# A change to a kernel

A Trainium2 kernel in raw Bass. Each change is traced through the code before it is run; then its result is given, and at the end why.

## The inputs

From the reference program:

~~~python
D_MODEL = 1024
BATCH = 1
SEQ = 1024
DEPTH = 2
N_MIXERS = 2
FOX_HEADS = 16
FOX_HEAD_DIM = D_MODEL // FOX_HEADS
Q_BLOCK = 128
SSM_D_INNER = 2 * D_MODEL
SSM_HEAD_DIM = 64
SSM_HEADS = SSM_D_INNER // SSM_HEAD_DIM
SSM_GROUPS = 8
SSM_HEADS_PER_GROUP = SSM_HEADS // SSM_GROUPS
SSM_STATE = 128
SSM_CONV = 4
SSM_CHUNK = 128
SSM_CONV_DIM = SSM_D_INNER + 2 * SSM_GROUPS * SSM_STATE
SSM_IN_DIM = SSM_D_INNER + SSM_CONV_DIM + SSM_HEADS
D_FF = 4 * D_MODEL
LN_EPS = 1e-5
RMS_EPS = 1e-5
kernel_name = 'hybrid_fox_ssd_sqrelu_deepnorm_adaln'
_drawn_inputs = setup_inputs
def setup_inputs(seed: int = 0) -> dict:
    key = jax.random.key(seed)
    ks = jax.random.split(key, 24)
    n_a = (DEPTH + 1) // 2
    n_b = DEPTH // 2
    beta = (8.0 * DEPTH) ** -0.25
    f32 = jnp.float32
    def nrm(k, shape, fan_in, s=1.0):
        return jax.random.normal(k, shape, f32) * (s * fan_in ** -0.5)
    def small(k, shape, s=0.02):
        return jax.random.normal(k, shape, f32) * s
    dt0 = jnp.exp(jax.random.uniform(ks[17], (n_b, SSM_HEADS), f32, np.log(1e-3), np.log(1e-1)))
    dt_bias = dt0 + jnp.log(-jnp.expm1(-dt0))
    a_log = jnp.log(jax.random.uniform(ks[18], (n_b, SSM_HEADS), f32, 1.0, 16.0))
    return {
        'x': jax.random.normal(ks[0], (BATCH, SEQ, D_MODEL), f32),
        'c': jax.random.normal(ks[1], (BATCH, D_MODEL), f32),
        'ada_w': nrm(ks[2], (DEPTH, D_MODEL, 6 * D_MODEL), D_MODEL, 0.1),
        'ada_b': small(ks[3], (DEPTH, 6 * D_MODEL), 0.01),
        'ln_mix_g': 1.0 + small(ks[4], (DEPTH, D_MODEL)),
        'ln_mix_b': small(ks[5], (DEPTH, D_MODEL)),
        'ln_mlp_g': 1.0 + small(ks[6], (DEPTH, D_MODEL)),
        'ln_mlp_b': small(ks[7], (DEPTH, D_MODEL)),
        'mlp_w1': nrm(ks[8], (DEPTH, D_MODEL, D_FF), D_MODEL),
        'mlp_w2': nrm(ks[9], (DEPTH, D_FF, D_MODEL), D_FF, beta),
        'fox_w_in': nrm(ks[10], (n_a, D_MODEL, 3 * D_MODEL + FOX_HEADS), D_MODEL),
        'fox_b_f': 2.0 + small(ks[11], (n_a, FOX_HEADS), 0.1),
        'fox_w_o': nrm(ks[12], (n_a, D_MODEL, D_MODEL), D_MODEL, beta),
        'ssm_w_in': nrm(ks[13], (n_b, D_MODEL, SSM_IN_DIM), D_MODEL),
        'ssm_conv_w': nrm(ks[14], (n_b, SSM_CONV, SSM_CONV_DIM), SSM_CONV),
        'ssm_conv_b': small(ks[15], (n_b, SSM_CONV_DIM)),
        'ssm_dt_bias': dt_bias,
        'ssm_a_log': a_log,
        'ssm_d': 1.0 + small(ks[16], (n_b, SSM_HEADS)),
        'ssm_norm_w': 1.0 + small(ks[19], (n_b, SSM_D_INNER)),
        'ssm_w_out': nrm(ks[20], (n_b, SSM_D_INNER, D_MODEL), SSM_D_INNER, beta),
    }
def setup_inputs(seed=0):
    import zlib
    import numpy as np
    out = dict(_drawn_inputs(seed))
    spreads = {}
    factors = {'ada_b': 3.74, 'fox_b_f': 5.192, 'ssm_conv_b': 5.975, 'ssm_d': 8.0, 'ssm_norm_w': 8.0}
    for name, (base, spread) in spreads.items():
        noise = np.random.default_rng([zlib.crc32(name.encode()), seed]).standard_normal(out[name].shape)
        drawn = base * np.exp(spread * noise) if base else spread * noise
        out[name] = __import__('jax').numpy.asarray(drawn.astype(out[name].dtype))
    for name, factor in factors.items():
        out[name] = (out[name] * factor).astype(out[name].dtype)
    return out
~~~

## The kernel

This version passes the check below. Parts that the changes do not touch are left out, as marked.

~~~python
import numpy as np
import concourse.bass as bass
from concourse import mybir
F32 = mybir.dt.float32
F32R = mybir.dt.float32r
ALU = mybir.AluOpType
ACT = mybir.ActivationFunctionType
AX = mybir.AxisListType
ds = bass.ds
P128 = 128
D = 1024
S = 1024
KT = D // P128
HALF = 512
# ... lines 15 to 17 left out
QB = S // P128
# ... lines 19 to 25 left out
ALPHA = (2.0 * 2) ** 0.25
# ... lines 27 to 30 left out
P_SSM = P_DT + 1
P_OUT = P_SSM + 6 * GROUPS
P_MLP1 = P_OUT + 2 * KT
P_END = P_MLP1 + 64
U_F = 8
U_FOX = U_F + 1
U_WO = U_FOX + 4 * PAIRS
U_OF_P = U_WO - P_WO
U_END = P_END + U_OF_P
# ... lines 40 to 42 left out
        self.sem, self.base, self.k = sem, 0, 0
# ... lines 44 to 58 left out
def build(nc, x, c, ada_w, ada_b, ln_mix_g, ln_mix_b, ln_mlp_g, ln_mlp_b, mlp_w1, mlp_w2,
# ... lines 60 to 69 left out
    UH, UL = keep("UH", [128, KT, S], F32R), keep("UL", [128, KT, S], F32R)
# ... lines 71 to 73 left out
    IDF, IDR = keep("IDF", [128, 128]), keep("IDR", [128, 128], F32R)
    ONESF = keep("ONESF", [128, 128])
# ... lines 76 to 79 left out
    COND = keep("COND", [128, 16])
    COLS = keep("COLS", [128, 4, 4, 8])
# ... lines 82 to 85 left out
    SMALL = keep("SMALL", [128, 16])
# ... lines 87 to 94 left out
    R = at("R", [128, KT, S], 64)
# ... lines 96 to 99 left out
    XIN = at("XIN", [128, KT, D], 0)
    ADA0 = at("ADA0", [128, KT, 2 * D], 32)
    RST = at("RST", [128, 2, S], 96)
    XU = at("XU", [128, 2, S], 32)
    VIN = at("VIN", [128, 3, 128], 104)
    QH, QL = at("QH", [128, 2, S], 32, F32R), at("QL", [128, 2, S], 40, F32R)
    KH, KL = at("KH", [128, 2, S], 48, F32R), at("KL", [128, 2, S], 56, F32R)
    VV = at("VV", [128, 2, QB, 2, 2, DH], 64, F32R)
    VT = at("VT", [128, S], 80)
    PE_ = at("PEXP", [128, S], 84)
    PN = at("PN", [128, 2, S], 88)
    PT = at("PT", [128, QB, 2, 128], 96, F32R)
    NCR = at("NCR", [128, S], 104, F32R)
    FZ, FM, FE, FU = (at(n, [128, S], 84 + 4 * i) for i, n in enumerate(("FZ", "FM", "FE", "FU")))
# ... lines 114 to 121 left out
    ES, MS, CS = at("ES", [128, HPG, 128], 64), at("MS", [128, HPG, 128], 66), at("CS", [128, HPG, 128], 68)
    XD, XE = at("XD", [128, 256], 70), at("XE", [128, 256], 71)
    BT = at("BT", [128, 128], 72)
    HS, HT = at("HS", [128, 256], 73), at("HT", [128, 256], 74)
    AROW = at("AROW", [128, S], 75, F32R)
    SEL = at("SEL", [128, 8, 128], 79, F32R)
    MASKS = at("MASKS", [128, HPG, 128], 83, F32R)
# ... lines 129 to 143 left out
    def pp(slot):
        return bank(2 * slot, 2)
    SEM = {}
    def sem(name):
        if name not in SEM:
            SEM[name] = nc.alloc_semaphore(name)
        return SEM[name]
    raw_in = [sem("raw_in0"), sem("raw_in1")]
    w_split = sem("w_split")
    pp_full = sem("pp_full")
    pp_free = sem("pp_free")
# ... lines 155 to 161 left out
    with nc.Block() as block:
        @block.sync
        def _(sp):
# ... lines 165 to 180 left out
            sp.dma_start(SMALL[96:128, 2:3], ssm_a_log.rearrange("a h -> h a")).then_inc(sem("small_in"), 16)
# ... lines 182 to 255 left out
        def _(pool):
# ... lines 257 to 264 left out
            do(pool.tensor_scalar(IDR[:], IDF[:], 1.0, 1.0, ALU.mult, ALU.mult))
# ... lines 266 to 275 left out
            def split(P, par, used):
                pool.wait_ge(raw_in[par], 16 * ((P - par) // 2 + 1) if isinstance(P, int) else used[1])
                if used[0] is not None:
                    pool.wait_ge(pp_full, used[0])
# ... lines 280 to 286 left out
            def ada(n, slot):
# ... lines 288 to 291 left out
                steps = [lambda: pool.tensor_tensor(v, v, cond, ALU.mult),
                         lambda: pool.tensor_tensor(v[:, 0:4], v[:, 0:4], v[:, 4:8], ALU.add),
                         lambda: pool.tensor_tensor(v[:, 0:2], v[:, 0:2], v[:, 2:4], ALU.add)]
# ... lines 295 to 297 left out
                pool.tensor_tensor(ADAACC[:, slot], v[:, 0], v[:, 1], ALU.add).then_inc(ada_done, 1)
# ... lines 299 to 302 left out
            panel(2, 0, U_F + 1)
# ... lines 304 to 311 left out
            pool.wait_ge(pp_full, U_WO - 1)
# ... lines 313 to 317 left out
            def panels(P0, P1, ada_too=False):
# ... lines 319 to 323 left out
            def low(n):
                for h in range(2):
                    v = slice(h * HALF, (h + 1) * HALF)
                    for k in range(KT):
                        pool.wait_ge(sem("uh"), 8 + 16 * n + 8 * h + k + 1)
                        pool.tensor_tensor(UL[:, k, v], U32[:, k % 2], UH[:, k, v].bitcast(F32), ALU.subtract).then_inc(sem("ul"), 1)
            panels(27, P_MLP0 + 2, True)
            low(0)
            panels(P_MLP0 + 2, P_MLP0 + 48, True)
            panels(P_MLP0 + 48, P_DT + 2)
# ... lines 334 to 352 left out
            panels(P_SSM + 3, P_OUT + 1)
# ... lines 354 to 359 left out
            for m in range(KT):
                if m < 6:
                    P = P_OUT + 2 + m
# ... lines 363 to 368 left out
            panels(P_OUT + 8, P_MLP1 + 2)
            low(2)
            panels(P_MLP1 + 2, P_END)
        @block.tensor
        def _(pe):
            def panel(slot, par, xh, xl, lo=0, hi=48, wait_k=None, wait_h=None):
                P_ = pp(slot)
                if wait_h is not None:
                    for h in range(2):
                        for k in range(KT):
                            wait_h(h, k)
                            v = slice(h * HALF, (h + 1) * HALF)
                            for j, (w, m) in enumerate(((WH, xh), (WH, xl), (WL, xh))):
                                mm = pe.matmul(P_[:, v], w[:, par, k, :], m[:, k, v], start=(k == 0 and j == 0),
                                               stop=(k == KT - 1 and j == 2))
                    return mm
                for n in range(lo, hi):
                    k, j = divmod(n, 6)
# ... lines 387 to 389 left out
                    mm = pe.matmul(P_[:, h * HALF:(h + 1) * HALF], w[:, par, k, :], v[:, k, h * HALF:(h + 1) * HALF],
                                   start=(k == 0 and j < 2), stop=(k == KT - 1 and j >= 4))
                return mm
            def begin(P, U, ahead=1):
                pe.wait_ge(w_split, P + 1)
                pe.wait_ge(pp_free, U + ahead)
            def two_panels(P, ul0):
                for k in range(2):
                    begin(P + k, P + k + U_OF_P)
                for h in range(2):
                    v = slice(h * HALF, (h + 1) * HALF)
                    for i in range(KT):
                        pe.wait_ge(sem("uh"), ul0 + 8 * h + i + 1)
                        for n, (w, m) in enumerate(((WH, UH), (WL, UH), (WH, UL))):
                            if n == 2:
                                pe.wait_ge(sem("ul"), ul0 + 8 * h + i + 1)
                            for k in range(2):
                                mm = pe.matmul(pp((P + k + U_OF_P) % 2)[:, v], w[:, (P + k) % 2, i, :], m[:, i, v],
                                               start=(i == 0 and n == 0), stop=(i == KT - 1 and n == 2))
                                if h == 1 and i == KT - 1 and n == 2:
                                    mm.then_inc(pp_full, 1)
# ... lines 411 to 416 left out
            for n, rows in enumerate((104, 112, 128)):
                mm = pe.transpose(bank(4)[:, 128 * n:128 * n + rows], VIN[0:rows, n, :], IDF[0:rows, 0:rows])
            mm.then_inc(sem("vec_ps"), 1)
            pe.wait_ge(sem("cond"), 1)
            for k in range(KT):
                pe.wait_ge(sem(f"ada0_{k}"), 16)
                for j in range(16):
                    mm = pe.matmul(bank(5)[:, j:j + 1], ADA0[:, k, j * 128:(j + 1) * 128], COND[:, k:k + 1],
                                   start=(k == 0 and j == 0), stop=(k == KT - 1), skip_group_check=True)
            mm.then_inc(sem("ada0_ps"), 1)
            pe.wait_ge(sem("xin0"), 16)
            pe.wait_ge(sem("xin1"), 16)
            for k in range(KT):
                pe.wait_ge(pp_free, k + 1)
                for t in range(QB):
                    mm = pe.transpose(pp(k % 2)[:, t * 128:(t + 1) * 128], XIN[:, t, k * 128:(k + 1) * 128], IDF[:])
                mm.then_inc(pp_full, 1)
            begin(0, U_F)
            panel(0, 0, UH, UL, wait_k=lambda k: pe.wait_ge(sem("ul"), k + 1)).then_inc(pp_full, 1)
            def fox(it, par, panels, attend):
                a = it - 1
                pb, ab = par, 1 - par
# ... lines 439 to 448 stand in the diff
                    if hi == 48:
                        mm.then_inc(pp_full, 1)
                        ada(3 * it + j, (par + j) % 2)
                def scores(t):
                    s, i = divmod(t, QB)
                    rows = slice(64 * s, 64 * s + 64)
                    n = 128 * (i + 1)
                    pe.wait_ge(sem("exp"), 16 * a + (t + 1))
                    for lo in range(0, n, HALF):
                        w = min(HALF, n - lo)
                        o = bank(2, 2)[:, lo:lo + w]
                        q, kk = slice(128 * i, 128 * i + 128), slice(lo, lo + w)
                        diag = lo + w == n
# ... lines 462 to 466 left out
                        mm = pe.matmul(o, ONES2[rows, :], NCR[rows, kk], start=False, stop=True)
                    mm.then_inc(sem("sc"), 1)
                def turn(t, b):
                    s, i = divmod(t, QB)
# ... lines 471 to 474 left out
                    for j in range(4 * b, min(4 * b + 4, i + 1)):
                        mm = pe.transpose(bank(4 + b)[:, 128 * (j % 4):128 * (j % 4) + 128], PN[:, t % 2, 128 * j:128 * j + 128], IDF[:])
                    mm.then_inc(sem("pt"), 1)
                def pv(t):
                    s, i = divmod(t, QB)
# ... lines 480 to 484 left out
                    for j in range(i + 1):
                        mm = pe.matmul(o, VV[:, ab, j, s].rearrange("p a d -> p (a d)"), PT[:, j].rearrange("p a q -> p (a q)"),
                                       start=(j == 0), stop=(j == i))
                    mm.then_inc(sem("pv"), 1)
                if attend:
                    pe.wait_ge(sem("ncr_in"), 32 * a + 32)
                    pe.wait_ge(pp_free, 4 * a + (U_FOX + 4))
                for t in range(18):
                    if attend:
                        if t < 16:
                            scores(t)
                        if t == 2:
                            pe.wait_ge(pp_free, 4 * a + (U_FOX + 6))
                        if t >= 2:
                            pv(t - 2)
                        if 1 <= t <= 16:
                            turn(t - 1, 0)
                    filler(2 * t)
# ... lines 503 to 513 stand in the diff
                for q, v in enumerate((TA, TB)):
                    for h in range(2):
                        mm = pe.matmul(bank(4 + 2 * q + h), ONESF[:], v[:, h * HALF:(h + 1) * HALF], start=True, stop=True)
                mm.then_inc(sem("stats"), 1)
            with pe.Fori(0, KT // 2) as r:
                for k in range(2):
                    P = P_WO + k
                    begin(2 * r + P, 2 * r + (P + U_OF_P), 1)
                    panel((P + U_OF_P) % 2, P % 2, UH, UL, wait_k=(lambda i: pe.wait_ge(sem("ulp"), i + 1)) if k == 0 else None).then_inc(pp_full, 1)
# ... lines 523 to 525 left out
            def mlp(layer, P0, ul0):
                def one(off, expr, k, xh, xl, ada_too, wait_k=None, wait_h=None):
                    P = P0 + off + k
                    begin(expr + P, expr + (P + U_OF_P), 1)
                    panel((P + U_OF_P) % 2, P % 2, xh, xl, wait_k=wait_k, wait_h=wait_h).then_inc(pp_full, 1)
# ... lines 531 to 556 left out
                second(False, 3)
            mlp(0, P_MLP0, 8)
            pe.wait_ge(ada_ev, ADA_JOBS + 2)
            stats(1)
            two_panels(P_DT, 24)
            def ssm(it, par, panels, scan):
# ... lines 563 to 571 stand in the diff
                            if 0 <= a_ < b_:
                                if a_ == 48 * k:
                                    begin(P_OUT + k, P_OUT + k + U_OF_P)
                                mm = panel((P_OUT + k + U_OF_P) % 2, (P_OUT + k) % 2, UH, UL, a_ - 48 * k, b_ - 48 * k,
                                           wait_k=(lambda t: pe.wait_ge(sem("ulp"), KT + t + 1)) if k == 0 else None)
                                if b_ == 48 * k + 48:
                                    mm.then_inc(pp_full, 1)
                        return
                    for j in range(0 if scan else 1, 6):
                        a, b = max(lo, 48 * j), min(hi, 48 * j + 48)
                        if a < b:
                            P = P_SSM + j
                            if a == 48 * j:
                                begin(6 * it + P, 6 * it + (P + U_OF_P), 1)
                            mm = panel((P + U_OF_P) % 2, P % 2, UH, UL, a - 48 * j, b - 48 * j)
                            if b == 48 * j + 48:
                                mm.then_inc(pp_full, 1)
                for cnk in range(QB):
                    if scan:
                        l = slice(128 * cnk, 128 * cnk + 128)
                        if cnk == 0:
# ... lines 593 to 596 left out
                        pe.wait_ge(sem("hs"), 8 * g + (cnk + 1))
                        for h in range(HPG):
                            pe.matmul(SG[:, 128 * h:128 * h + 128], SEL[:, h], AROW[:, l], start=(h == 0), stop=False, skip_group_check=True)
                        mm = pe.matmul(SG, IDR[:], MASKS[:].rearrange("p h n -> p (h n)"), start=False, stop=True, skip_group_check=True)
                        mm.then_inc(sem("sg"), 1)
                        for h in range(HPG):
                            mm = pe.matmul(EB[:, 128 * h:128 * h + 128], SEL[:, 4 + h], AROW[:, l], start=True, stop=True)
                        mm.then_inc(sem("eb"), 1)
                        pe.wait_ge(sem("ms"), 8 * g + (cnk + 1))
                        pe.transpose(TR[:, 0:128], xs[:, 0, l], IDF[:])
# ... lines 607 to 613 stand in the diff
                        for h in range(HPG):
                            o, t = YB[:, 128 * h:128 * h + 128], slice(128 * (h // 2), 128 * (h // 2) + 128)
                            pe.matmul(o, XD[:, t], MS[:, h], start=True, stop=False)
                            mm = pe.matmul(o, HS[:, t], CS[:, h], start=False, stop=True)
# ... lines 618 to 624 stand in the diff
                    for h in range(2):
                        mm = pe.matmul(bank(4 + h), ONESF[:], SQ2[:, h * HALF:(h + 1) * HALF], start=True, stop=True)
                    mm.then_inc(sem("rms"), 1)
                else:
                    pe.wait_ge(sem("dtrows"), 1)
                    for q, v in enumerate((DTT, ACS, DDE)):
                        for j in range(QB):
                            mm = pe.transpose(bank(4, 2)[:, 256 * q + 32 * j:256 * q + 32 * j + 32],
                                              v[96:128, 128 * j:128 * j + 128], IDF[96:128, 96:128])
                    mm.then_inc(sem("tab_ps"), 1)
            rounds(pe, ssm)
            for f, (xh, xl) in enumerate(((UH, UL), (HH, HL))):
                with pe.Fori(1 - f, KT // 2) as r:
                    for k in range(2):
                        P = P_OUT + 8 * f + k
                        begin(2 * r + P, 2 * r + (P + U_OF_P), 1)
                        panel((P + U_OF_P) % 2, P % 2, xh, xl,
                              wait_k=(lambda i: pe.wait_ge(sem("hlp"), i + 1)) if f == 1 and k == 0 else None).then_inc(pp_full, 1)
# ... lines 643 to 645 left out
            for t in range(QB):
                if t % 4 == 0:
                    pe.wait_ge(sem("rfin"), KT * (t // 4 + 1))
                pe.wait_ge(pp_free, U_END + t + 1)
                for k in range(KT):
                    mm = pe.transpose(pp((U_END + t) % 2)[:, k * 128:(k + 1) * 128], R[:, k, t * 128:(t + 1) * 128], IDF[:])
                mm.then_inc(pp_full, 1)
        def v_flat(ps):
            return ps.rearrange("p (b d) -> p b d", d=DH)
        def v_part(par, part):
            return VV[:, par].rearrange("p j s c d -> p (j s) c d")[:, :, part]
# ... lines 657 to 662 stand in the diff
            own = Count(sem("act_c"))
            def link(ins):
                own.inc(ins)
                act.wait_ge(own.sem, own.n)
            act.sem_inc(sem("exp"), 1)
            act.sem_inc(sem("pv_ev"), 1)
            act.sem_inc(sem("yout"), 32)
            act.wait_ge(sem("vecs"), 4)
            act.activation(COND[:, 8:16], COND[:, 8:16], ACT.Tanh).then_inc(sem("condt"), 1)
            act.wait_ge(sem("mod0"), 2)
            for k in range(KT):
                act.wait_ge(pp_full, k + 1)
                if k >= 2:
                    act.wait_ge(sem("ul"), k - 1)
# ... lines 677 to 685 stand in the diff
                act.wait_ge(sem("sp_m"), n + 1)
                act.activation(e[q96], m[q96], ACT.Exp, scale=-1.0).then_inc(sem("sp_e"), 1)
                act.wait_ge(sem("sp_u"), n + 1)
                link(act.activation(l[q96], u[q96], ACT.Ln))
                act.wait_ge(sem("sp_r"), n + 1)
                act.activation(u[q96], l[q96], ACT.Exp, scale=-1.0).then_inc(sem("sp_l"), 1)
            log1p_exp(0, FM, FE, FU, FL)
            act.wait_ge(sem("fcum"), 1)
            act.activation(FNH[q96], FC[q96], ACT.Copy).then_inc(sem("fnh"), 1)
# ... lines 695 to 700 left out
            def load_ncr(pair):
                for s in range(2):
                    src = CSCR[ds(2 * pair + s, 1)].rearrange("a b n -> (a b) n")
                    act.dma_start(NCR[64 * s:64 * s + 2, :].bitcast(F32), src).then_inc(sem("ncr_in"), 16)
            load_ncr(0)
            def fox(it, par, panels, attend):
# ... lines 707 to 715 stand in the diff
                        act.activation((QH, KH)[j][:, par], pp(0), ACT.Copy, scale=(DH ** -0.5, 1.0)[j]).then_inc(sem("qkvh"), 1)
                def hi(t, b):
                    nb = min(4, t % QB + 1 - 4 * b)
                    act.wait_ge(sem("pt"), 24 * a + (uses(t) + b + 1))
                    act.activation(PT[:, 4 * b:4 * b + nb, 0], bank(4 + b)[:, 0:128 * nb].rearrange("p (a b) -> p a b", b=128),
                                   ACT.Copy).then_inc(sem("pth"), 1)
                for t in range(18):
                    if attend:
                        if 1 <= t <= 16:
                            hi(t - 1, 0)
                        if t >= 2 and t % 2 == 1:
                            act.wait_ge(sem("pv"), 16 * a + (t - 1))
                            act.activation(OSUM[:].rearrange("p (b q) -> p b q", q=128),
                                           bank(6)[0:64].rearrange("p (b c q) -> p b c q", b=2, q=128)[:, :, 0],
                                           ACT.Copy).then_inc(sem("ocopy"), 1)
                        if t < 16:
                            n = 128 * (t % QB + 1)
                            act.wait_ge(sem("mx"), 16 * a + (t + 1))
                            act.wait_ge(sem("p"), 16 * a + (t + 1))
                            act.activation(PE_[:, 0:n], bank(2, 2)[:, 0:n], ACT.Exp, bias=NEGM[:, t % 2:t % 2 + 1],
                                           accum_out=RSUM[:, t % 2:t % 2 + 1]).then_inc(sem("exp"), 1)
                            if t == 15 and panels:
# ... lines 738 to 745 stand in the diff
                    act.dma_start(R[:, m], XSCR[n, m]).then_inc(sem(f"r_in{m}"), 16)
            def squares(n, U):
                for m in range(KT):
                    act.wait_ge(pp_free, U + m + 3)
                    if m == 0:
# ... lines 751 to 756 left out
            def result(t):
                act.wait_ge(pp_full, U_END + t + 1)
                if t >= 2:
                    act.wait_ge(outd[t % 2], 16 * (t // 2))
                act.activation(OST[:, t % 2], pp((U_END + t) % 2), ACT.Copy).then_inc(pp_free, 1)
                act.wait_ge(pp_free, U_END + t + 3)
                act.dma_start(out[0, 128 * t:128 * t + 128, :], OST[:, t % 2]).then_inc(outd[t % 2], 16)
            def norm(n, to_scratch=None, last=False):
                act.wait_ge(sem("stats"), n + 1)
                for h in range(2):
                    act.activation(LS[:, h * HALF:(h + 1) * HALF], bank(4 + h), ACT.Square, scale=1.0 / D).then_inc(sem("ls"), 1)
# ... lines 768 to 771 left out
                for h in range(2):
                    v = slice(h * HALF, (h + 1) * HALF)
                    act.activation(LA[:, v], LV[:, v], ACT.Exp, scale=-0.5).then_inc(sem("la"), 1)
                for h in range(2):
                    v = slice(h * HALF, (h + 1) * HALF)
                    for k in range(KT):
                        act.wait_ge(sem("xn"), 16 * n + 8 * h + k + 1)
                        if last:
                            if h == 1 and k % 2 == 0:
                                result(k // 2)
                            act.activation(R[:, k, v], R[:, k, v], ACT.Identity, bias=VEC2[:, 56 + k:57 + k],
                                           scale=VEC2[:, 40 + k:41 + k]).then_inc(sem("rfin"), 1)
# ... lines 784 to 786 left out
                        link(act.activation(U32[:, k % 2], R[:, k, v], ACT.Identity, bias=COLS[:, n, 1, k:k + 1],
                                            scale=COLS[:, n, 0, k:k + 1]))
                        act.activation(UH[:, k, v], U32[:, k % 2], ACT.Copy).then_inc(sem("uh"), 1)
# ... lines 790 to 801 left out
            def mlp_act(layer, U0):
                c0 = own.n
                with act.Fori(0, 4) as f:
                    with act.Fori(0, KT // 2) as r:
                        own.at(c0 + 8 * f + 2 * r)
                        for k in range(2):
                            U = 16 * f + 2 * r + (U0 + k)
                            T = (TA, TB)[k]
                            act.wait_ge(pp_full, U + 1)
                            act.wait_ge(pp_free, U + 2)
                            act.wait_ge(sem("hl"), 8 * f + 2 * r + (32 * layer + k + 1))
                            act.activation(T[:], pp((U0 + k) % 2), ACT.Relu).then_inc(pp_free, 1)
                            act.wait_ge(pp_free, U + 3)
                            link(act.activation(T[:], T[:], ACT.Square))
                            act.activation(HH[:, ds(2 * r + k, 1)], T[:].unsqueeze(1), ACT.Copy).then_inc(sem("hh"), 1)
# ... lines 817 to 820 left out
            def conv_in(it, j):
                U = 6 * it + (P_SSM + j + U_OF_P)
                act.wait_ge(pp_full, U + 1)
                act.wait_ge(pp_free, U + 2)
                act.wait_ge(sem("silu"), 6 * it + (j + 1))
                col = (it + 16, it + 24, 2 * it, 2 * it + 1)[j]
                act.activation(XP[:, 3:3 + S], pp((P_SSM + j + U_OF_P) % 2), ACT.Copy).then_inc(pp_free, 1)
                act.wait_ge(pp_free, U + 3)
                act.activation(CT[:], XP[:, 3:3 + S], ACT.Identity, bias=CBH[:, ds(col, 1)],
                               scale=VEC3[:, ds(col + 96, 1)]).then_inc(sem("ct"), 1)
            conv_in(0, 0)
            act.activation(SMALL[q96, 3:4], SMALL[q96, 2:3], ACT.Exp).then_inc(sem("alog"), 1)
            log1p_exp(1, DDE, DE, DU, DL)
            act.wait_ge(sem("acs"), 1)
            act.activation(EAC[q96], ACS[q96], ACT.Exp).then_inc(sem("eac"), 1)
            act.activation(DDE[q96], DDE[q96], ACT.Exp).then_inc(sem("dde"), 1)
            act.wait_ge(sem("eac"), 1)
            for n, src in enumerate((ACS, EAC)):
                act.activation(RWH[n][q96], src[q96], ACT.Copy).then_inc(sem("rwh"), 1)
            act.wait_ge(sem("rwl"), 2)
            act.wait_ge(sem("rwh"), 2)
            for n, t in enumerate((RWH[0], RWL[0], RWH[1], RWL[1])):
                act.dma_start(ASCR[n], t[q96].bitcast(F32)).then_inc(sem("ascr"), 16)
# ... lines 844 to 846 left out
            def ssm(it, par, panels, scan):
                g = it - 1
                gp = 1 - par
                def take(j):
                    if j < 4:
                        if not (j == 0 and not scan):
                            conv_in(it, j)
                        act.wait_ge(sem("conv"), 4 * it + (j + 1))
                        act.activation(TT[:], CT[:], ACT.Tanh).then_inc(sem("tt"), 1)
                    else:
                        ps = pp((P_SSM + j + U_OF_P) % 2)
                        act.wait_ge(pp_full, 6 * it + (P_SSM + j + U_OF_P + 1))
                        act.wait_ge(sem("silu"), 6 * it + (j + 1))
                        act.activation(CT[:], ps, ACT.Copy, scale=0.5).then_inc(sem("zh"), 1)
                        act.activation(TT[:], ps, ACT.Tanh, scale=0.5).then_inc(pp_free, 1)
                def rstd(g_):
# ... lines 863 to 865 left out
                    act.activation(RS2[:], RS2[:], ACT.Exp, scale=-0.5).then_inc(sem("rsa"), 1)
                if not panels:
# ... lines 868 to 872 left out
                for cnk in range(QB):
                    if scan:
                        act.wait_ge(sem("tr"), 8 * g + (cnk + 1))
                        act.activation(BT[:], bank(6)[:, 256:384], ACT.Copy).then_inc(sem("bt"), 1)
                        act.wait_ge(sem("seg"), 8 * g + (cnk + 1))
                        act.activation(ES[:], ES[:], ACT.Exp).then_inc(sem("es"), 1)
                        if cnk == 0 and not (isinstance(it, int) and it == 1):
                            rstd(it - 2)
                    if panels and cnk in EVICT:
                        take(EVICT[cnk])
                if scan and panels:
# ... lines 884 to 889 left out
                if panels:
                    take(5)
# ... lines 892 to 910 left out
            for t in range(4, QB):
                result(t)
            for q in outd:
                act.wait_ge(q, 8 * QB)
        @block.vector
        def _(dve):
# ... lines 917 to 920 left out
            dve.sem_inc(pp_free, 2)
# ... lines 922 to 927 left out
            dve.memset(SMALL[:], 0.0).then_inc(sem("small_z"), 1)
# ... lines 929 to 938 left out
            dve.scalar_tensor_tensor(out=COND[:, 0:8], in0=COND[:, 8:16], scalar=1.0, in1=COND[:, 0:8],
                                     op0=ALU.add, op1=ALU.mult).then_inc(sem("cond"), 1)
# ... lines 941 to 945 left out
            dve.tensor_tensor(MOD[:, 0:16], bank(5)[:, 0:16], VEC1[:, 0:16], ALU.add).then_inc(sem("mod0"), 1)
            dve.wait_ge(sem("mod0"), 1)
            dve.tensor_scalar(COLS[:, 3, 0], MOD[:, 8:16], 1.0, None, ALU.add).then_inc(sem("mod0"), 1)
            for k in range(KT):
                dve.wait_ge(sem("uh"), k + 1)
                dve.tensor_tensor(UL[:, k], XU[:, k % 2], UH[:, k].bitcast(F32), ALU.subtract).then_inc(sem("ul"), 1)
            q96 = slice(96, 128)
            def log1p_exp(n, z, m, e, u, l):
                dve.scalar_tensor_tensor(out=m[q96], in0=z[q96], scalar=-1.0, in1=z[q96], op0=ALU.mult, op1=ALU.max).then_inc(sem("sp_m"), 1)
                dve.wait_ge(sem("sp_e"), n + 1)
                dve.tensor_scalar(u[q96], e[q96], 1.0, None, ALU.add).then_inc(sem("sp_u"), 1)
                dve.wait_ge(sem("sp_u"), n + 1)
                dve.scalar_tensor_tensor(out=m[q96], in0=u[q96], scalar=-1.0, in1=e[q96], op0=ALU.add, op1=ALU.subtract).then_inc(sem("sp_r"), 1)
                dve.wait_ge(sem("sp_l"), n + 1)
                dve.wait_ge(sem("sp_r"), n + 1)
# ... lines 961 to 970 stand in the diff
            link(dve.memset(FM[q96], 1.0))
            dve.tensor_tensor_scan(FC[q96], FM[q96], FZ[q96], 0.0, ALU.mult, ALU.add).then_inc(sem("fcum"), 1)
            dve.wait_ge(sem("fnh"), 1)
            dve.tensor_tensor(FNL[q96], FC[q96], FNH[q96].bitcast(F32), ALU.subtract).then_inc(sem("fnl"), 1)
            def ada(n):
                dve.wait_ge(ada_ps, n + 1)
                dve.tensor_tensor(MOD[:, ds(n + 16, 1)], bank(7)[:, 0:1], VEC1[:, ds(n + 16, 1)], ALU.add).then_inc(ada_ev, 1)
            def fox(it, par, panels, attend):
# ... lines 979 to 984 stand in the diff
                                                 op0=ALU.mult, op1=ALU.subtract).then_inc(pp_free, 1)
                    elif j == 1:
                        dve.tensor_tensor(KL[:, par], pp(0), KH[:, par].bitcast(F32), ALU.subtract).then_inc(pp_free, 1)
                    else:
                        dve.tensor_tensor(v_part(par, 1), v_flat(pp(0)), v_part(par, 0).bitcast(F32), ALU.subtract).then_inc(pp_free, 1)
                    ada(3 * it + j)
                def lo(t, b):
                    nb = min(4, t % QB + 1 - 4 * b)
# ... lines 993 to 995 left out
                def output(t):
                    s, i = divmod(t, QB)
# ... lines 998 to 1001 left out
                    dve.tensor_tensor(tmp, tmp, o[0:64, :, 1], ALU.add).then_inc(sem("osum"), 1)
                    dve.wait_ge(sem("osum"), e + 1)
                    dve.tensor_tensor(tmp, tmp, o[64:128, :, 0], ALU.add).then_inc(sem("osum"), 1)
                    dve.wait_ge(sem("osum"), e + 2)
                    dst = Y0[64 * s:64 * s + 64, ds(a, 1), 128 * (i - 1):128 * (i + 1)].rearrange("p o (b q) -> p (o b) q", q=128)
                    dve.tensor_tensor(dst, tmp, o[64:128, :, 1], ALU.add).then_inc(sem("pv_ev"), 1)
                for t in range(18):
                    if attend:
                        n = 128 * (t % QB + 1)
# ... lines 1011 to 1014 left out
                        if 1 <= t <= 16:
                            lo(t - 1, 0)
                        if t >= 2 and t % 2 == 1:
                            output(t - 2)
                        if t < 16:
                            dve.wait_ge(sem("exp"), 16 * a + (t + 2))
                            dve.reciprocal(RINV[:, v], RSUM[:, v]).then_inc(sem("rinv"), 1)
                            dve.wait_ge(sem("rinv"), 16 * a + (t + 1))
# ... lines 1023 to 1030 stand in the diff
                g, b = VEC2[:, g_at:g_at + 8], VEC2[:, b_at:b_at + 8]
                link(dve.tensor_scalar(C[:, 3], MOD[:, sc_at:sc_at + 8], 1.0, None, ALU.add))
                link(dve.tensor_tensor(C[:, 0], C[:, 3], g, ALU.mult))
                link(dve.tensor_tensor(C[:, 1], C[:, 3], b, ALU.mult))
                link(dve.tensor_tensor(C[:, 1], C[:, 1], MOD[:, sh_at:sh_at + 8], ALU.add))
                link(dve.tensor_scalar(C[:, 2], g, ALPHA, None, ALU.mult))
                link(dve.tensor_scalar(C[:, 3], b, ALPHA, None, ALU.mult))
            def gate(n, at_):
                link(dve.tensor_scalar(G1[:, n], MOD[:, at_:at_ + 8], 1.0, None, ALU.add))
            def add_up(n, m, U, ada_n=None):
                dve.wait_ge(pp_full, U + 1)
                if n % 2 == 0:
                    dve.wait_ge(sem(f"r_in{m}"), 16 * (n // 2 + 1))
                dve.scalar_tensor_tensor(out=R[:, m], in0=pp(U % 2), scalar=G1[:, n, m:m + 1], in1=R[:, m],
                                         op0=ALU.mult, op1=ALU.add).then_inc(pp_free, 1)
                if ada_n is not None:
                    ada(ada_n)
                dve.wait_ge(pp_free, U + 3)
                if m == 1:
                    link(dve.tensor_tensor(TA[:], R[:, 0], R[:, 1], ALU.add))
                elif m > 1:
                    link(dve.tensor_tensor(TA[:], TA[:], R[:, m], ALU.add))
                if m > 0:
                    dve.wait_ge(sem("sqa"), 8 * n + m + 1)
                    dve.tensor_tensor(TB[:], TB[:], SQ[:], ALU.add).then_inc(sem("sqd"), 1)
                    dve.wait_ge(sem("sqd"), 7 * n + m)
            def norm(n, last=False):
                for h in range(2):
# ... lines 1059 to 1061 left out
                    dve.tensor_scalar(LV[:, v], LV[:, v], 0.0, EPS, ALU.max, ALU.add).then_inc(sem("lv"), 1)
# ... lines 1063 to 1065 left out
                for h in range(2):
# ... lines 1067 to 1069 left out
                    for k in range(KT):
                        link(dve.tensor_tensor(R[:, k, v], R[:, k, v], LA[:, v], ALU.mult))
                        dve.tensor_tensor(R[:, k, v], R[:, k, v], LB[:, v], ALU.add).then_inc(sem("xn"), 1)
                if last:
                    return
                for k in range(KT):
                    dve.wait_ge(sem("uh"), 8 + 16 * n + 8 + k + 1)
                    dve.tensor_scalar(R[:, k], R[:, k], COLS[:, n, 2, k:k + 1], COLS[:, n, 3, k:k + 1], ALU.mult, ALU.add).then_inc(sem("rp"), 1)
# ... lines 1078 to 1085 left out
            def mlp_dve(layer, U0, n):
# ... lines 1087 to 1095 left out
                with dve.Fori(0, 3) as f:
                    first(f, layer == 0)
                    with dve.Fori(0, KT // 2) as r:
                        for k in range(2):
                            U = 16 * f + 2 * r + (U0 + 8 + k)
                            dve.wait_ge(pp_full, U + 1)
                            dve.wait_ge(pp_free, U + 2)
                            dve.scalar_tensor_tensor(out=R[:, ds(2 * r + k, 1)], in0=pp((U0 + k) % 2).unsqueeze(1),
                                                     scalar=G1[:, n, ds(2 * r + k, 1)], in1=R[:, ds(2 * r + k, 1)],
                                                     op0=ALU.mult, op1=ALU.add).then_inc(pp_free, 1)
# ... lines 1106 to 1114 left out
                dve.wait_ge(pp_free, U0 + 56 + 2)
# ... lines 1116 to 1120 left out
            dve.wait_ge(pp_full, P_DT + U_OF_P + 1)
            dve.tensor_scalar(DZ[q96], pp((P_DT + U_OF_P) % 2)[q96], SMALL[q96, 1:2], None, ALU.add).then_inc(pp_free, 1)
            dve.wait_ge(pp_free, P_DT + U_OF_P + 3)
            log1p_exp(1, DZ, DDE, DE, DU, DL)
            dve.wait_ge(sem("xspill1"), 16 * KT)
            link(dve.scalar_tensor_tensor(out=DTT[q96], in0=DZ[q96], scalar=0.0, in1=DL[q96], op0=ALU.max, op1=ALU.add))
            dve.wait_ge(sem("alog"), 1)
            link(dve.tensor_scalar(SMALL[q96, 4:5], SMALL[q96, 3:4], -1.0, None, ALU.mult))
            link(dve.tensor_scalar(DZ[q96], DTT[q96], SMALL[q96, 4:5], None, ALU.mult))
            for j in range(QB):
                l = slice(128 * j, 128 * j + 128)
                scan_ = dve.tensor_tensor_scan(ACS[q96, l], ONESF[q96], DZ[q96, l], 0.0, ALU.mult, ALU.add)
            link(scan_)
            acs_c = ACS[q96].rearrange("p (c l) -> p c l", l=128)
            dve.tensor_tensor(DDE[q96].rearrange("p (c l) -> p c l", l=128), acs_c[:, :, 127:128].broadcast_to([32, QB, 128]),
                              acs_c, ALU.subtract).then_inc(sem("acs"), 1)
            for n, src in enumerate((ACS, EAC)):
                dve.wait_ge(sem("rwh"), n + 1)
                dve.tensor_tensor(RWL[n][q96], src[q96], RWH[n][q96].bitcast(F32), ALU.subtract).then_inc(sem("rwl"), 1)
            dve.wait_ge(sem("dde"), 1)
            dve.tensor_tensor(DDE[q96], DDE[q96], DTT[q96], ALU.mult).then_inc(sem("dtrows"), 1)
            link(dve.memset(HS[:], 0.0))
            def ssm(it, par, panels, scan):
# ... lines 1144 to 1146 left out
                SG, EB, TR, YB = bank(4), bank(5), bank(6), bank(7)
                def heads(v, n=128):
                    return v.rearrange("p (h n) -> p h n", n=n)
                def per_head(tab, cnk, n):
                    return tab[:, cnk, ds(4 * g, HPG)].unsqueeze(2).broadcast_to([128, HPG, n])
                def take(j):
                    if j < 4:
                        col = (it + 16, it + 24, 2 * it, 2 * it + 1)[j]
                        dve.wait_ge(sem("ct"), 4 * it + (j + 1))
                        for tap in (2, 1, 0):
                            ins = dve.scalar_tensor_tensor(out=CT[:], in0=XP[:, tap:tap + S], scalar=VEC3[:, ds(col + 32 * tap, 1)],
                                                           in1=CT[:], op0=ALU.mult, op1=ALU.add)
                            if tap:
                                ins.then_inc(sem("tap"), 1)
                                dve.wait_ge(sem("tap"), 8 * it + (2 * j + 3 - tap))
                        ins.then_inc(sem("conv"), 1)
                    if j >= 4:
                        if not (isinstance(it, int) and it == 0):
                            dve.wait_ge(sem("yout"), 32 * it)
                        dve.wait_ge(pp_free, 6 * it + (P_SSM + j + U_OF_P + 3))
                        silu(j, YR[:, par, j - 4])
                def silu(j, dst):
                    if j < 4:
                        dve.wait_ge(sem("tt"), 4 * it + (j + 1))
                    dve.scalar_tensor_tensor(out=dst, in0=TT[:], scalar=1.0, in1=CT[:], op0=ALU.add, op1=ALU.mult).then_inc(sem("silu"), 1)
                def silu_late(cnk):
                    if panels and cnk - 1 in EVICT and EVICT[cnk - 1] < 4:
                        j = EVICT[cnk - 1]
# ... lines 1175 to 1180 left out
                for cnk in range(QB):
                    if scan:
                        l = slice(128 * cnk, 128 * cnk + 128)
                        e = 8 * g + cnk
                        if cnk == 0:
# ... lines 1186 to 1188 left out
                        dve.tensor_tensor(ES[:], heads(SG), per_head(TAC, cnk, 128), ALU.subtract).then_inc(sem("seg"), 1)
                        silu_late(cnk)
                        dve.wait_ge(sem("bt"), e + 1)
                        dve.tensor_tensor(heads(XD[:], 64), heads(TR[:, 0:256], 64), per_head(TDT, cnk, 64), ALU.mult)
                        dve.tensor_tensor(heads(XE[:], 64), heads(TR[:, 0:256], 64), per_head(TDE, cnk, 64), ALU.mult)
# ... lines 1194 to 1198 left out
                        for h in range(HPG):
                            t, rows = h // 2, slice(64 * (h % 2), 64 * (h % 2) + 64)
                            ins = dve.scalar_tensor_tensor(out=XD[rows, 128 * t:128 * t + 128], in0=xs[rows, t, l],
                                                           scalar=DCOL[rows, ds(2 * g + t, 1)], in1=YB[rows, 128 * h:128 * h + 128],
                                                           op0=ALU.mult, op1=ALU.add)
# ... lines 1204 to 1206 left out
                        if cnk < QB - 1:
                            dve.tensor_tensor(heads(HT[:], 64), heads(HS[:], 64), heads(EB)[:, :, 127:128].broadcast_to([128, HPG, 64]),
                                              ALU.mult).then_inc(sem("ht"), 1)
                            dve.wait_ge(sem("ht"), 7 * g + (cnk + 1))
                            dve.wait_ge(sem("st"), 7 * g + (cnk + 1))
                            dve.tensor_tensor(HS[:], HT[:], SG[:, 0:256], ALU.add).then_inc(sem("hs"), 1)
# ... lines 1213 to 1221 left out
                if scan:
                    dve.wait_ge(sem("ysa"), 2 * g + 2)
                    dve.tensor_tensor(SQ2[:], SQ2[:], RS2[:], ALU.add).then_inc(sem("ysq"), 1)
                    dve.wait_ge(sem("rms"), g + 1)
                    dve.tensor_scalar(RS2[:], bank(4, 2), 1.0 / 256, EPS, ALU.mult, ALU.add).then_inc(sem("rms_ev"), 1)
# ... lines 1227 to 1235 left out
            for m in range(KT):
                U = P_OUT + m + U_OF_P
                dve.wait_ge(pp_full, U + 1)
                dve.wait_ge(sem(f"r_in{m}"), 32)
                dve.scalar_tensor_tensor(out=R[:, m], in0=pp(U % 2), scalar=G1[:, 2, m:m + 1], in1=R[:, m],
                                         op0=ALU.mult, op1=ALU.add).then_inc(pp_free, 1)
            dve.wait_ge(pp_free, P_OUT + KT + U_OF_P + 2)
# ... lines 1243 to 1265 left out
~~~

## The check

Each version is built for the chip and then run in the instruction-level simulator with its race detector on. The run must end, and the outputs must be finite and agree with the reference within bounds. A version can fail by a data race, a semaphore race, a deadlock, NaN or inf, wrong values, a read of memory that it has not written, or a refusal by the build. The simulator fills memory that was never written with NaN and refuses most reads of bytes that still belong to an earlier tile.

## Change 1, to the kernel above

~~~diff
--- before.py
+++ after.py
@@ -439,10 +439,15 @@
                 p0 = 1 + par
                 u0 = 4 * it + U_FOX
                 def filler(n):
-                    j, i = divmod(n, 12)
-                    if not panels or i == 11:
+                    j, i = divmod(n, 11)
+                    if panels and n == 33:
+                        pe.wait_ge(pp_free, u0 + (3 + 2))
+                        for b in range(QB):
+                            mm = pe.transpose(pp(0)[:, 128 * b:128 * b + 128], VT[:, 128 * b:128 * b + 128], IDF[:])
+                        mm.then_inc(pp_full, 1)
+                    if not panels or i == 10 or n >= 33:
                         return
-                    lo, hi = 48 * i // 11, 48 * (i + 1) // 11
+                    lo, hi = 48 * i // 10, 48 * (i + 1) // 10
                     if i == 0:
                         begin(3 * it + (P_FOX + j), u0 + j, 2)
                     mm = panel(0, (p0 + j) % 2, UH, UL, lo, hi)
@@ -503,11 +508,6 @@
                     if attend and 1 <= t <= 16 and (t - 1) % QB >= 4:
                         turn(t - 1, 1)
                     filler(2 * t + 1)
-                if panels:
-                    pe.wait_ge(pp_free, u0 + (3 + 2))
-                    for j in range(QB):
-                        mm = pe.transpose(pp(0)[:, 128 * j:128 * j + 128], VT[:, 128 * j:128 * j + 128], IDF[:])
-                    mm.then_inc(pp_full, 1)
             rounds(pe, fox)
             def stats(n):
                 pe.wait_ge(sem("sqd"), 7 * (n + 1))
@@ -563,9 +563,9 @@
                 g = it - 1
                 xs, bc = XS[1 - par], BC[1 - par]
                 SG, EB, TR, YB = bank(4), bank(5), bank(6), bank(7)
-                def filler(lo, hi):
+                def filler(piece, lo, hi):
                     if not panels:
-                        i = lo // 18 - 4
+                        i = piece - 4
                         a, b = 8 * i, 8 * i + 8
                         for k in range(2):
                             a_, b_ = max(a, 48 * k), min(b, 48 * k + 48)
@@ -607,7 +607,7 @@
                         pe.transpose(TR[:, 128:256], xs[:, 1, l], IDF[:])
                         pe.transpose(TR[:, 256:384], bc[:, 0, l], IDF[:])
                         pe.matmul(TR[:, 384:512], bc[:, 0, l], bc[:, 1, l], start=True, stop=True).then_inc(sem("tr"), 1)
-                    filler(36 * cnk, 36 * cnk + 18)
+                    filler(2 * cnk, 36 * cnk, 36 * cnk + 14)
                     if scan:
                         pe.wait_ge(sem("ms"), 8 * g + (cnk + 2))
                         pe.wait_ge(sem("yev"), 8 * g + (cnk + 1))
@@ -618,7 +618,7 @@
                         mm.then_inc(sem("yps"), 1)
                         if cnk < QB - 1:
                             pe.matmul(SG[:, 0:256], BT[:], XE[:], start=True, stop=True).then_inc(sem("st"), 1)
-                    filler(36 * cnk + 18, 36 * cnk + 36)
+                    filler(2 * cnk + 1, 36 * cnk + 14, 36 * cnk + 36)
                 if scan:
                     pe.wait_ge(sem("ysq"), g + 1)
                     pe.wait_ge(sem("hs"), 8 * g + 9)
@@ -657,6 +657,7 @@
         def uses(t):
             s, i = divmod(t, QB)
             return 12 * s + [0, 1, 2, 3, 4, 6, 8, 10][i]
+        TAKEN = {4: 0, 10: 1, 15: 2, 17: 3}
         EVICT = {2: 0, 3: 1, 4: 2, 6: 3, 7: 4}
         @block.scalar
         def _(act):
@@ -677,9 +678,9 @@
                     act.wait_ge(xsp0[k % 2], 16 * (k // 2))
                 ps = pp(k % 2)
                 link(act.activation(XU[:, k % 2], ps, ACT.Identity, bias=MOD[:, k:k + 1], scale=COLS[:, 3, 0, k:k + 1]))
+                act.activation(RST[:, k % 2], ps, ACT.Copy, scale=ALPHA).then_inc(pp_free, 1)
                 act.activation(UH[:, k], XU[:, k % 2], ACT.Copy).then_inc(sem("uh"), 1)
-                act.activation(RST[:, k % 2], ps, ACT.Copy, scale=ALPHA).then_inc(pp_free, 1)
-                act.wait_ge(pp_free, k + 3)
+                act.wait_ge(sem("uh"), k + 1)
                 act.dma_start(XSCR[0, k], RST[:, k % 2]).then_inc(xsp0[k % 2], 16)
             q96 = slice(96, 128)
             def log1p_exp(n, m, e, u, l):
@@ -707,9 +708,11 @@
                 a = it - 1
                 u0 = 4 * it + U_FOX
                 def take(j):
-                    act.wait_ge(pp_full, u0 + (j + 1))
+                    if j < 3:
+                        act.wait_ge(pp_full, u0 + (j + 1))
                     if j == 2:
                         act.activation(VT[:], pp(0), ACT.Copy).then_inc(pp_free, 1)
+                    elif j == 3:
                         act.wait_ge(pp_full, u0 + 4)
                         act.activation(v_part(par, 0), v_flat(pp(0)), ACT.Copy).then_inc(sem("qkvh"), 1)
                     else:
@@ -738,8 +741,8 @@
                                 load_ncr(it)
                         if 1 <= t <= 16 and (t - 1) % QB >= 4:
                             hi(t - 1, 1)
-                    if panels and t in (5, 11, 17):
-                        take(t // 6)
+                    if panels and t in TAKEN:
+                        take(TAKEN[t])
             rounds(act, fox)
             def reload(n, m0=0, m1=KT):
                 for m in range(m0, m1):
@@ -961,10 +964,10 @@
                 link(dve.tensor_tensor(m[q96], m[q96], u[q96], ALU.mult))
                 link(dve.tensor_tensor(l[q96], l[q96], m[q96], ALU.subtract))
             dve.wait_ge(pp_full, U_F + 1)
+            dve.tensor_scalar(FZ[q96], pp(0)[q96], SMALL[q96, 0:1], None, ALU.add).then_inc(pp_free, 1)
+            dve.wait_ge(pp_free, U_F + 3)
             for q in xsp0:
                 dve.wait_ge(q, 8 * KT)
-            dve.tensor_scalar(FZ[q96], pp(0)[q96], SMALL[q96, 0:1], None, ALU.add).then_inc(pp_free, 1)
-            dve.wait_ge(pp_free, U_F + 3)
             log1p_exp(0, FZ, FM, FE, FU, FL)
             link(dve.tensor_scalar(FZ[q96], FZ[q96], -1.0, 0.0, ALU.mult, ALU.max))
             link(dve.tensor_tensor(FZ[q96], FZ[q96], FL[q96], ALU.add))
@@ -979,6 +982,9 @@
                 a = it - 1
                 u0 = 4 * it + U_FOX
                 def take(j):
+                    if j == 2:
+                        return
+                    j = min(j, 2)
                     dve.wait_ge(sem("qkvh"), 3 * it + (j + 1))
                     if j == 0:
                         dve.scalar_tensor_tensor(out=QL[:, par], in0=pp(0), scalar=DH ** -0.5, in1=QH[:, par].bitcast(F32),
@@ -1023,8 +1029,8 @@
                             dve.tensor_scalar(PN[:, t % 2, 0:n], PE_[:, 0:n], RINV[:, v], None, ALU.mult).then_inc(sem("p"), 1)
                         if 1 <= t <= 16 and (t - 1) % QB >= 4:
                             lo(t - 1, 1)
-                    if panels and t in (5, 11, 17):
-                        take(t // 6)
+                    if panels and t in TAKEN:
+                        take(TAKEN[t])
             rounds(dve, fox)
             def columns(n, g_at, b_at, sc_at, sh_at):
                 C = COLS[:, n]
~~~

### Trace

1. The diff, hunk by hunk.
 - PE fox `filler`: period 12 becomes 11 and ten pieces replace eleven; the V transposes move into `n == 33`. Touches pp(0), VT, pp_free, pp_full.
 - PE: the transposes after the t loop are removed, with their `pp_free, u0 + 5` wait.
 - PE ssm `filler(piece, lo, hi)`: the split of 36 moves from 18 to 14.
 - New dict `TAKEN = {4: 0, 10: 1, 15: 2, 17: 3}`.
 - ACT prologue: the RST copy goes before the UH copy; the DMA now waits on `uh` k+1 instead of pp_free k+3.
 - ACT fox `take`: VT is j=2, the V part is j=3.
 - DVE prologue: FZ and its pp_free wait move ahead of the xsp0 waits.
 - DVE fox `take`: j=2 returns, j=3 maps to 2.
 - Both t loops use TAKEN.

2. Filler coverage. For n=0..35, `divmod(n, 11)` gives j=0 for n=0..10, j=1 for 11..21, j=2 for 22..32. i=10 returns. Pieces are 48*i//10: 0, 4, 9, 14, 19, 24, 28, 33, 38, 43, 48. They are contiguous and the last has hi=48, so pp_full is raised at n=9, 20 and 31. At n=33 (t=16, second filler) the transposes raise the fourth. Values 33..35 return afterwards by `n >= 33`, so j=3 never reaches `panel`. Four pp_full increments per round, in the same order as before.

3. Do the pp(0) waits still cover reuse? U_F=8, U_FOX=9, and pp_free starts at 2. Round 0 has u0=9. Panel 0 waits pp_free 11, which is 2 plus eight ACT evictions plus FZ. Panel 1 waits 12 (Q evicted by DVE), panel 2 waits 13 (K), the transposes wait u0+5=14, which is the VT copy. That VT copy both frees pp(0) and completes VT, so the transposes read written bytes. The next round's panel 0 waits 4+9+2=15, the V eviction. Each count is met only by the intended increments: K's is ordered before VT's by panel 2's `begin`, and V's follows VT's through pp_full and qkvh.

4. The ACT `take`: j=0,1 wait pp_full u0+1, u0+2 and go to the `else` branch with QH, KH. j=2 waits u0+3, writes VT and increments pp_free. j=3 waits u0+4, writes `v_part(par, 0)` and increments qkvh. Thus qkvh gains three per round. DVE j=0,1 wait 3*it+1 and +2; TAKEN's 3 becomes 2 and waits 3*it+3. Its last branch writes the low V part and then runs `ada(3 * it + 2)`. All three ada jobs are evicted, in order.

5. Can the new schedule deadlock? At t=4 ACT's `take(0)` needs PE's n=9, PE's last act of t=4. On the way PE needs scores(4) with exp 16a+5 (exp starts at 1, so tile 3), pv(2), and turn(3,0), which needs DVE's tile 3. None needs a later ACT operation: hi(3,0) and exp(4) stand before the take.
 At t=10, n=20 follows turn(9,0); same shape. At t=15, n=31 follows turn(14,1), and ACT issues hi(14,1) before its take. DVE's take at 15 returns at once, so DVE goes on to lo(15,...) at t=16.
 PE at t=16 runs pv(14), turn(15,0), turn(15,1), then waits for VT; ACT's VT copy belongs to t=15 and needs only n=31. At t=17 PE does pv(15), ACT copies it, DVE outputs it, and both then take V, whose transposes are already issued. No cycle appears. The waits inside `turn` and `pv` are partly left out.

6. Round 0 (no attend) and the last round (no panels). Without attend the fillers run straight through with the step 3 waits, and ACT and DVE take in the order 0,1,2,3. Without panels `panels and n == 33` is false and the filler returns. The attend waits 4a+13 and 4a+15 equal Q+K evicted and all four evicted, counts that are unchanged.

7. Does an earlier take overwrite live data? QH[par] at t=4 was last read by the previous round's scores(15). PE issued those before this round's panel, and matmuls complete in program order, so pp_full covers them. VT was last read by the previous round's transposes, which pp_full covered. In round 0, QH at 32..40 KiB overlaps XU; panel U_F waited for ul 8, hence every read of XU was complete. Transposes write banks 0-1, scores 2-3, turns 4-5, pv bank 6, ada bank 7: no bank is newly shared.

8. Moved FZ. FZ occupies 84..88 KiB; RST 96..104; ADA0 32..96. ADA0's readers ended before `ada0_ps`, which precedes mod0 and the ACT evictions. So FZ does not touch RST and may precede the xsp0 waits. FU at 96 does overlap RST, but DVE writes it inside `log1p_exp`, still after both xsp0 waits. ACT's writes there wait on sp_m and later signals, also after them.

9. Is pp_free still singly ordered? Panel 0 needs only pp_free 9, seven evictions, so could DVE's increment overtake ACT's eighth? DVE has waited uh 8 in the UL loop. With the new order the RST copy of k=7, which carries pp_free, precedes the UH copy that carries uh on the same strict FIFO. In the old order the UH copy came first and the xsp0 wait supplied this edge; now the swap supplies it. DVE's wait for 11 then means all eight and its own.

10. The spill DMA. `act.wait_ge(sem("uh"), k + 1)` must cover the RST copy, one instruction earlier. The Trainium skill calls the ScalarE queue strict FIFO, and it says a semaphore update attached to an engine instruction fires on completion. Whether a later ACT completion formally covers an earlier one is not stated as plainly as for matmuls. The printed DVE code leans on that in-order completion: the XD multiplication carries no increment. ACT uh is incremented only by ACT here, so k+1 names this very copy. RST slot reuse keeps its xsp0 wait, and XU reuse its ul wait. PE's release of pp(k%2) still comes after both reads: XU's is linked, RST's carries pp_free.

11. SSM split. Boundaries 48, 96, 144, 192, 240: at cnk 1 the pieces are 36..50..72, so 48 stays in the first; cnk 2 72..86..108 puts 96 in the second; 144 opens cnk 4; cnk 5 180..194..216 puts 192 in the first; cnk 6 216..230..252 puts 240 in the second. Under 18 each was in the same piece, so every `begin` and pp_full keeps its place among the scan waits. The no-panels branch used lo//18, which equalled 2*cnk or 2*cnk+1, exactly the new `piece`. The 96 pieces remain covered.

12. Names: TAKEN sits beside EVICT in the enclosing scope, before the scalar and vector blocks. `b` in the filler is local. The transposes keep their operands, so legality is unchanged.

13. Weighing: no fault was found. The riskiest new access is the spill DMA's read of RST under the uh wait, closed by `act.wait_ge(sem("uh"), k + 1)` with ACT's in-order queue; next is FZ's pp_free increment, closed by the swapped copies. The forecast is a pass, with remaining doubt in the left-out lines and in ACT completion order.

Verdict before the run: it passes the check (chance of passing: 86 in 100).

### Result

The version passed the check.

## Why change 1 passed

A near version failed with a semaphore race:

~~~text
SemaphoreRace: DVE (I-11197) increments semaphore 104:pp_free from 10 to 11 and is not ordered after Activation (I-9151)'s wait for it >= 10, which can be met by Activation (I-9149) (incremented it to 10) and also by this update: on hardware the wait may pass after either.
~~~

From that version to this one:

~~~diff
--- before.py
+++ after.py
@@ -679,7 +679,7 @@
                 ps = pp(k % 2)
                 link(act.activation(XU[:, k % 2], ps, ACT.Identity, bias=MOD[:, k:k + 1], scale=COLS[:, 3, 0, k:k + 1]))
+                act.activation(RST[:, k % 2], ps, ACT.Copy, scale=ALPHA).then_inc(pp_free, 1)
                 act.activation(UH[:, k], XU[:, k % 2], ACT.Copy).then_inc(sem("uh"), 1)
-                act.activation(RST[:, k % 2], ps, ACT.Copy, scale=ALPHA).then_inc(pp_free, 1)
-                act.wait_ge(pp_free, k + 3)
+                act.wait_ge(sem("uh"), k + 1)
                 act.dma_start(XSCR[0, k], RST[:, k % 2]).then_inc(xsp0[k % 2], 16)
             q96 = slice(96, 128)
~~~

The fragile place is the moved `FZ` read on DVE. Its `.then_inc(pp_free, 1)` no longer follows the `xsp0` waits.

The rule behind the message: an increment that could also meet a wait must be ordered after that wait, or after the increments that the wait counted. `pp_free` starts at 2, so at k = 7 the old `act.wait_ge(pp_free, k + 3)` asks for 10. ACT's own `RST` copy supplies 10, and DVE's FZ then takes it to 11. DVE has waited for `uh` 8, yet in the near version nothing orders that increment after ACT's wait or after ACT's increment to 10, whose `RST` copy follows the `UH` copy there. The message reports this: the wait for >= 10 "can be met by" the ACT increment "and also by this update".

In the starting kernel the same wait stood safely. Its DMA was issued after the wait, and DVE waited `dve.wait_ge(q, 8 * KT)` on that DMA before FZ.

Here `act.wait_ge(sem("uh"), k + 1)` replaces it, and the printed increments of `uh` up to that point are all ACT's. The swap puts the RST copy before the UH copy, so on ACT's strict-FIFO queue the `uh` count stands behind the RST write. DVE's `uh` 8 likewise stands behind ACT's eighth `pp_free` increment. No run of either edit alone is shown.

On a chip. No chip run of this version is shown, and a pass in the simulator leaves that open.

The trace in hindsight. The forecast was right. Steps 9 and 10 decided it: step 9 asked whether DVE's increment could overtake ACT's eighth and credited the swap with replacing the lost `xsp0` edge, and step 10 noted that `uh` is raised by ACT alone. Neither said outright that the removed wait for 10 was the one DVE could meet; the near version's message adds that. Step 5 rested on left-out waits in `turn` and `pv`, and step 10 left open whether a later ACT completion covers an earlier one. The pass settles both for the simulator only.

To carry over. When an increment of a shared counting semaphore moves ahead of a wait on another engine's DMA, check every wait on that semaphore which the DMA had placed before the increment; waiting on a semaphore raised only by the waiting engine, after the producing copy, removes the ambiguity.
